# Transformer block: two gated feed-forwards, a mixer, gated embedding and norm

A Trainium2 kernel in Tile, and a series of changes to it. Each change is traced through the code, then its result is given.

The kernel takes 256 tokens of width 2048 through two gated feed-forwards around a mixer, then a gated embedding and a final norm. Weights come in the sequence of `order`; each F32 pair is split into a high and a low F32R tile, and TensorE does three matmuls per product into PSUM. In `ffn` each group with `ns` above 0 takes some weight pairs plainly and the rest through seven products of quarters and sums of quarters, which stand in the `todo` of the group before it. Side work is written as generators in `Lanes`: every `lanes.step()` advances the head of each lane by one segment, lane 0 first, so the yields fix where its instructions stand in the code. Slots of a tag are reused when all accesses of their holder are done, and dependencies follow the order of the code.

## The inputs

The reference program's inputs, by name, type and shape:

~~~text
x: float32 [1, 256, 2048]
p: float32 [1, 1, 256, 256]
ffn1_norm: float32 [1, 2048]
ffn1_w_gu: float32 [1, 2048, 11264]
ffn1_w_down: float32 [1, 5632, 2048]
mix_norm: float32 [1, 2048]
w_in: float32 [1, 2048, 7184]
dn_conv: float32 [1, 4, 3072]
dn_a_log: float32 [1, 8]
dn_dt_bias: float32 [1, 8]
dn_out_norm: float32 [1, 128]
w_out: float32 [1, 2048, 2048]
ffn2_norm: float32 [1, 2048]
ffn2_w_gu: float32 [1, 2048, 11264]
ffn2_w_down: float32 [1, 5632, 2048]
ple_norm: float32 [1, 2048]
ple_w_gate: float32 [1, 2048, 2048]
ple_w_proj: float32 [1, 256, 2048]
final_norm: float32 [2048]
~~~

## The kernel

This version passes the check below. Parts that the changes do not touch are left out, as marked.

~~~python
from contextlib import ExitStack
import numpy as np
import concourse.bass as bass
import concourse.tile as tile
from concourse import mybir
from concourse._compat import with_exitstack
from concourse.masks import make_identity
F32 = mybir.dt.float32
F32R = mybir.dt.float32r
AF = mybir.ActivationFunctionType
ALU = mybir.AluOpType
AX = mybir.AxisListType
P = 128
T = 256
D = 2048
DFF = 5632
NB = 512
KD = D // P
KF = DFF // P
H = 8
LEAD = 2
PARTS = ((0, 3), (3, 7), (7, 11))
NS = 4
NS_DOWN = tuple(3 if i1 - i0 == 4 else 2 for i0, i1 in PARTS)
W_IN_ORDER = (2, 0, 4, 3, 1, 5, 8, 10, 12, 9, 11, 13, 6, 7)
PLAIN = {"1": 2, "2": 1}
EPS = 1e-6
QSCALE = P ** -0.5
@with_exitstack
def block_kernel(ctx, tc, a, out):
    nc = tc.nc
    PSUM = bass.MemoryType.PSUM
    cp = ctx.enter_context(tc.tile_pool(name="cp", bufs=1))
    wp = ctx.enter_context(tc.tile_pool(name="wp", bufs=1))
    act = ctx.enter_context(tc.tile_pool(name="act", bufs=1))
    sm = ctx.enter_context(tc.tile_pool(name="sm", bufs=1))
    ps = ctx.enter_context(tc.tile_pool(name="ps", bufs=1, space=PSUM))
    def mm_ps(name):
        return ps.tile([P, NB], F32, tag="mm", name=name, bufs=4)
    def mx_ps(name):
        return ps.tile([P, NB], F32, tag="mx", name=name, bufs=4)
    lanes = Lanes(4)
    dr = ctx.enter_context(tc.tile_pool(name="dr", bufs=1, space=bass.MemoryType.DRAM))
    def weight_pair(src, pool=wp, bufs=3, parts=1):
        raw = wp.tile([P, 2, NB], F32, tag="raw", name="raw", bufs=4)
        hi = pool.tile([P, 2, NB], F32R, tag="whi", name="whi", bufs=bufs)
        lo = pool.tile([P, 2, NB], F32R, tag="wlo", name="wlo", bufs=bufs)
        for i in range(parts):
            j = slice(2 * i // parts, 2 * (i + 1) // parts)
            nc.sync.dma_start(out=raw[:, j, :], in_=src[:, j, :])
        for i in range(parts):
            j = slice(2 * i // parts, 2 * (i + 1) // parts)
            nc.scalar.copy(hi[:, j, :], raw[:, j, :])
            nc.vector.tensor_tensor(out=lo[:, j, :], in0=raw[:, j, :], in1=hi[:, j, :], op=ALU.subtract)
        return hi, lo
    order, split, done = [], [], [0, 0]
    def next_weights():
# ... lines 58 to 70 left out
        return split.pop(0)[1]
    def accumulate(outs, xs, nk):
        for g in range(nk // 2):
            whi, wlo = next_weights()
            for j in range(2):
                k = 2 * g + j
                xh, xl = xs(k)
                for t in range(2):
                    c = slice(t * P, (t + 1) * P)
                    st, sp = k == 0, k == nk - 1
                    nc.tensor.matmul(outs[t], xh[:, c], whi[:, j, :], start=st, stop=False)
                    nc.tensor.matmul(outs[t], xh[:, c], wlo[:, j, :], start=False, stop=False)
                    nc.tensor.matmul(outs[t], xl[:, c], whi[:, j, :], start=False, stop=sp)
            lanes.step()
    def products(ps_t, t, xs, ws, n):
        for g, (whi, wlo) in enumerate(ws):
            for j in range(2):
                k = 2 * g + j
                xh, xl = xs(k)
                c = slice(t * P, (t + 1) * P)
                nc.tensor.matmul(ps_t, xh[:, c], whi[:, j, n], start=k == 0, stop=False)
                nc.tensor.matmul(ps_t, xh[:, c], wlo[:, j, n], start=False, stop=False)
                nc.tensor.matmul(ps_t, xl[:, c], whi[:, j, n], start=False, stop=k == 2 * len(ws) - 1)
    zero = act.tile([P, NB], F32, tag="junk", name="zero", bufs=1)
    nc.vector.memset(zero[:, 0:P], 0.0)
    idle = mx_ps("idle")
    for _ in range(10):
        nc.tensor.matmul(idle[:, 0:P], zero[:, 0:P], zero[:, 0:P], start=True, stop=True)
    fill = sm.tile([P, 64], F32, tag="fill", name="fill")
    nc.gpsimd.memset(fill, 0.0)
    gains = cp.tile([P, 4, KD], F32, tag="gains", name="gains")
    nc.scalar.dma_start(out=gains, in_=a["gains"])
    h = act.tile([P, 2, D], F32, tag="h", name="h")
    ident = cp.tile([P, P], F32, tag="ident", name="ident")
    make_identity(nc, ident)
    mhalf = cp.tile([P, 2 * H], F32, tag="mhalf", name="mhalf")
    nc.vector.memset(mhalf, -0.5)
    warm = cp.tile([P, 16], F32, tag="warm", name="warm")
    nc.scalar.copy(warm, mhalf)
    def new_nT():
        hi = [act.tile([P, 4, T], F32R, tag="nTh", name="nTh", bufs=4) for _ in range(4)]
        lo = [act.tile([P, 4, T], F32R, tag="nTl", name="nTl", bufs=4) for _ in range(4)]
        return hi, lo
    def picker(hi, lo):
        return lambda k: (hi[k // 4][:, k % 4, :], lo[k // 4][:, k % 4, :])
    def split_scaled(hi, lo, src, gain):
        nc.scalar.activation(hi, src, AF.Copy, scale=gain)
        nc.vector.scalar_tensor_tensor(out=lo, in0=src, scalar=gain, in1=hi.bitcast(F32),
                                       op0=ALU.mult, op1=ALU.subtract)
    def transposed(src, dst=None):
        scr = dr.tile([P, 2, 4, P], F32, tag="scr", name="scr", bufs=2)
        tmp = [act.tile([P, 4, P], F32, tag="nat", name="tb", bufs=4) for _ in range(2)]
        for t in range(2):
            nc.vector.transpose(tmp[t].rearrange("p c (j x) -> p c j x", j=4),
                                src(t).rearrange("p (j c x) -> p c j x", j=4, c=4))
        yield
        for t in range(2):
            nc.sync.dma_start(out=scr[:, t], in_=tmp[t])
        yield
        if dst is None:
            dst = [act.tile([P, 4, P], F32, tag="nat", name="tT", bufs=4) for _ in range(2)]
        for c in range(4):
            part = slice(32 * c, 32 * c + 32)
            if isinstance(dst, list):
                for t in range(2):
                    nc.sync.dma_start(out=dst[t][part], in_=scr[:, t, c, :].rearrange("(q x) i -> x q i", q=4))
            else:
                nc.sync.dma_start(out=dst[part], in_=scr[:, :, c, :].rearrange("(q x) t i -> x t q i", q=4))
        yield
        yield
        return dst
    def norm_block_behind(nT, which, j, tmp):
        hi, lo = nT
        yield
        tT = tmp()
        yield from transposed(lambda t: h[:, t, block(j)], tT)
        for kk in range(4):
            split_scaled(*(n[j][:, kk, :].rearrange("p (t q y) -> p (t q) y", t=2, q=4) for n in (hi, lo)),
                         tT[:, :, :, 32 * kk:32 * kk + 32].rearrange("p t q y -> p (t q) y"),
                         gains[:, which, 4 * j + kk:4 * j + kk + 1])
            if kk == 1:
                yield
    def norm_block(nT, which, j, tmp, lane=0):
        if j < 3:
            lanes.add(lane, norm_block_behind(nT, which, j, tmp))
            return
        hi, lo = nT
        for kk in range(2):
            tr = mx_ps("tr_n")
            for q in range(2):
                k = 4 * j + 2 * kk + q
                for t in range(2):
                    nc.tensor.transpose(tr[:, q * T + t * P:q * T + (t + 1) * P],
                                        h[:, t, k * P:(k + 1) * P], ident)
            for q in range(2):
                k = 4 * j + 2 * kk + q
                split_scaled(hi[j][:, 2 * kk + q, :], lo[j][:, 2 * kk + q, :],
                             tr[:, q * T:(q + 1) * T], gains[:, which, k:k + 1])
    def sumsq(stat, t, c, col):
        n = c.stop - c.start
        junk = act.tile([P, NB], F32, tag="junk", name="junk", bufs=1)
        nc.scalar.activation(junk[:, 0:n], h[:, t, c], AF.Square, accum_out=stat[:, t, col:col + 1])
    def block(j):
        return slice(j * NB, (j + 1) * NB)
    def new_stat():
        st = sm.tile([P, 2, 5], F32, tag="stat", name="stat", bufs=2)
        nc.vector.memset(st, 0.0)
        return st
    def rstd(stat, t=None):
        st, n = (stat, 2) if t is None else (stat[:, t:t + 1, :], 1)
        r = sm.tile([P, n], F32, tag="rstd", name="rstd", bufs=2)
        nc.vector.tensor_reduce(out=r, in_=st, axis=AX.X, op=ALU.add)
        nc.vector.tensor_scalar(out=r, in0=r, scalar1=1.0 / D, scalar2=EPS, op0=ALU.mult, op1=ALU.add)
        r2 = sm.tile([P, n], F32, tag="rstd2", name="rstd2", bufs=2)
        nc.gpsimd.tensor_tensor(out=r2, in0=r, in1=mhalf[:, 0:n], op=ALU.pow)
        return r2
    current, sides = [None], {}
    class Group:
        def __init__(self, kind, part, src, quarters, ns, bank, nb=0):
            self.kind, self.part, self.src, self.ns, self.nb, self.bank = kind, part, src, ns, nb, bank
            self.quarters, self.raw = quarters, {}
            self.last = part == len(PARTS) - 1
            self.banks = self.follower = None
            self.plain = [(b, g) for b in range(2) for g in range(ns, len(src[0]))]
            if kind == "dn" and nb == 0:
                self.plain.sort(key=lambda x: x[1] >= len(src[0]) - 2)
            self.sums = self.all_sums()
        def new_banks(self):
            new = mx_ps if self.bank else mm_ps
            self.banks = [new(x) for x in (("d0", "d1") * 2 if self.kind == "dn" else ("g0", "g1", "u0", "u1"))]
        def load(self, j, b):
            self.raw[j, b] = raw = current[0].tile([P, NS, NB], F32, tag=self.home[j, b], name="R")[:, 0:self.ns]
            self.queue.dma_start(out=raw, in_=self.quarters[b][j])
        def loads(self, last=None):
            free = [last.home[q] for q in ((0, 1), (1, 0), (0, 0), (1, 1))] if last else ["R0", "R1", "R2", "R3"]
            self.queue = nc.gpsimd if last else nc.sync
            use = (0, 0), (0, 1), (1, 1), (1, 0)
            self.home = dict(zip(use, free))
            return [("load", lambda q=q: self.load(*q)) for q in use]
        def all_sums(self):
            fp = current[0]
            def halved(j, b):
                w = self.raw[j, b]
                hi = fp.tile([P, NS, NB], F32R, tag="shi", name="shi", bufs=2)[:, 0:self.ns]
                lo = fp.tile([P, NS, NB], F32R, tag="slo", name="slo", bufs=2)[:, 0:self.ns]
                nc.scalar.copy(hi, w)
                nc.vector.tensor_tensor(out=lo, in0=w, in1=hi, op=ALU.subtract)
                return hi, lo
            def add(x, y):
                nc.vector.tensor_tensor(out=self.raw[x], in0=self.raw[x], in1=self.raw[y], op=ALU.add)
            def add_loaded(x, y):
                nc.gpsimd.dma_start(out=self.raw[x], in_=self.quarters[y[1]][y[0]], accum_op=ALU.add)
            for i, q in enumerate(((0, 0), (0, 0), (0, 0), (0, 1), (1, 0), (0, 0), (1, 1))):
                ws = halved(*q)
                if i == 0:
                    add((0, 0), (0, 1))
                    add_loaded((0, 1), (1, 1))
                elif i == 1:
# ... lines 229 to 232 left out
        def product(self, i):
# ... lines 234 to 238 left out
            for g in range(self.ns):
                xh, xl = sides[self.kind](i, g)
                st, sp = i < 4 and g == 0, i < 4 and g == self.ns - 1
                nc.tensor.matmul(out, xh, whi[:, g, :], start=st, stop=False, skip_group_check=True)
                nc.tensor.matmul(out, xh, wlo[:, g, :], start=False, stop=False, skip_group_check=True)
                nc.tensor.matmul(out, xl, whi[:, g, :], start=False, stop=sp, skip_group_check=True)
            def add(out, x, op):
                part = act.tile([P, NB], F32, tag="nat", name="part", bufs=4)
                nc.scalar.copy(part, x)
                nc.vector.tensor_tensor(out=out, in0=out, in1=part, op=op)
# ... lines 249 to 254 left out
    def plan(n):
        def sources(name, blk):
            q, pairs = a[name + "q"][blk], a[name][blk]
            return [q[:, :, g, :].rearrange("j p n -> p j n") for g in range(q.shape[2])] + \
                [pairs[g] for g in range(pairs.shape[0])], q
        groups = []
        for p, (i0, i1) in enumerate(PARTS):
            for i in range(i0, i1):
                plain = PLAIN[n]
                if i < plain:
                    src = [([a[f"w_gu{n}0"][2 * i + b][g] for g in range(KD // 2)], None) for b in range(2)]
                else:
                    src = [sources("w_gu" + n, 2 * (i - plain) + b) for b in range(2)]
                groups.append(Group("gu", p, [x[0] for x in src], [x[1] for x in src], NS if i >= plain else 0,
                                    len(groups) % 2))
            for nb in (0, 2):
                src = [sources(f"w_down{n}{p}", nb + b) for b in range(2)]
                groups.append(Group("dn", p, [x[0] for x in src], [x[1] for x in src], NS_DOWN[p], len(groups) % 2, nb))
        if n == "1":
            groups[0].plain.sort(key=lambda x: x[1])
        made, carried = [], []
        for i, group in enumerate(groups):
            group.follower = follower = groups[i + 1] if i + 1 < len(groups) else None
            after = groups[i + 2] if i + 2 < len(groups) else None
            n_plain = len(group.plain)
            at, loads, carried = [], {0: carried}, []
            if follower is not None and follower.ns:
                first = 8 if not group.ns else 1 if group.kind == follower.kind else 2
                at = [min(first + j, n_plain - 1) for j in range(7)]
                if not group.ns:
                    loads.setdefault(max(at[0] - 5, 0), []).extend(follower.loads())
                if after is not None and after.ns:
                    *three, last = after.loads(follower)
                    for x, one in zip((4, 5, 6), three):
                        loads.setdefault(at[x], []).append(one)
                    carried = [last]
            todo = []
            for j, (b, g) in enumerate(group.plain):
                todo.append(("plain", (b, g)))
                order.append(("pair", group.src[b][g]))
                for x in range(7):
                    if at and at[x] == j:
                        todo.append(("seventh", x))
                        order.append(("sum", follower))
                order.extend(loads.get(j, []))
            made.append((group, todo))
        return made
    ffn_plan = {"1": plan("1")}
    order += [("pair", a["w_in"][blk][g]) for blk in W_IN_ORDER for g in range(KD // 2)]
    order += [("pair", a["w_out"][nb][g]) for nb in range(4) for g in range(KD // 2)]
    ffn_plan["2"] = plan("2")
    for nb in range(3):
        order += [("pair", a["w_pg"][nb][g]) for g in range(KD // 2)] + [("pair", a["w_pp"][nb])]
    order.append(("pair", a["w_pp"][3]))
    def halves(kind, his, los, ns, wait=0):
        for _ in range(wait):
            yield
        fp = current[0]
        sh = fp.tile([P, NS, 2, 2, P], F32R, tag="Sh", name="Sh")
        sl = fp.tile([P, NS, 2, 2, P], F32R, tag="Sl", name="Sl")
        def side(i, g):
            if i in (0, 4, 5):
                k, t = 2 * (g % 2) + (i > 0), i // 5
                c = slice(t * P, (t + 1) * P)
                return his[g // 2][:, k, c], los[g // 2][:, k, c]
            j, t = {1: (1, 1), 2: (0, 0), 3: (0, 1), 6: (1, 0)}[i]
            return sh[:, g, j, t, :], sl[:, g, j, t, :]
        sides[kind] = side
        for g0 in range(0, ns, 2):
            n = min(2, ns - g0)
            hi, lo = his[g0 // 2], los[g0 // 2]
            x = fp.tile([P, 2 * NB], F32, tag="sil", name="S")[:, 0:n * NB]
            nc.vector.tensor_tensor(out=x, in0=hi[:, 0:2 * n].bitcast(F32).rearrange("p k x -> p (k x)"),
                                    in1=lo[:, 0:2 * n].bitcast(F32).rearrange("p k x -> p (k x)"), op=ALU.add)
            xv = x.rearrange("p (g j t y) -> p g j t y", g=n, j=2, t=2)
            a11, a12, a21, a22 = (xv[:, :, j, t, :] for t in range(2) for j in range(2))
            for o, y, z, op in ((a22, a21, a22, ALU.subtract), (a21, a21, a11, ALU.subtract),
                                (a11, a22, a11, ALU.subtract), (a12, a11, a12, ALU.add)):
                nc.vector.tensor_tensor(out=o, in0=y, in1=z, op=op)
            sx = [y[:, g0:g0 + n].rearrange("p g j t y -> p (g j t y)") for y in (sh, sl)]
            nc.scalar.copy(sx[0], x)
            nc.vector.tensor_tensor(out=sx[1], in0=x, in1=sx[0], op=ALU.subtract)
            yield
    def ffn(n, nT, r, scale, next_norm, stat):
        xs = picker(*nT)
        late = callable(r)
        with tc.tile_pool(name="ffn", bufs=1) as fp:
            hTh, hTl = [], []
            def down_input(u, sil, th, tl, landing, back):
                for t in range(2):
                    nc.vector.scalar_tensor_tensor(out=sil[:, t, :], in0=u[t], scalar=r[:, t:t + 1], in1=sil[:, t, :],
                                                   op0=ALU.mult, op1=ALU.mult)
                yield
                tb = fp.tile([P, 4, 2, P], F32, tag="tT", name="tb")
                for t in range(2):
                    nc.vector.transpose(tb[:, :, t].rearrange("p c (j x) -> p c j x", j=4),
                                        sil[:, t, :].rearrange("p (j c x) -> p c j x", j=4, c=4))
                yield
                scr = dr.tile([P, 4, 2, P], F32, tag="scr2", name="scr2", bufs=2)
                nc.sync.dma_start(out=scr, in_=tb)
                for _ in range(landing):
                    yield
                tT = fp.tile([P, 4, 2, P], F32, tag="tT", name="tT")
                for c in range(4):
                    nc.sync.dma_start(out=tT[32 * c:32 * c + 32].rearrange("x q t i -> x q (t i)"),
                                      in_=scr[:, c].rearrange("(q x) t i -> x q (t i)", q=4))
                for _ in range(back):
                    yield
                for t in range(2):
                    hi, lo = (x[:, :, t * P:(t + 1) * P].rearrange("p j (q y) -> p q j y", q=4) for x in (th, tl))
                    tv = tT[:, :, t].rearrange("p q (j y) -> p q j y", j=4)
                    nc.scalar.copy(hi, tv)
                    nc.vector.tensor_tensor(out=lo, in0=tv, in1=hi, op=ALU.subtract)
            def gated(g):
                sil = fp.tile([P, 2, NB], F32, tag="sil", name="sil")
                for t in range(2):
                    nc.scalar.activation(sil[:, t, :], g[t], AF.Silu, scale=r[:, t:t + 1])
                return sil
            nxt = None
            current[0] = fp
            lanes.add(1, halves("gu", *nT, NS, 6 if late else 0))
            for group, todo in ffn_plan[n]:
                dn = group.kind == "dn"
                i0 = PARTS[group.part][0]
                if dn and group.nb and not group.last:
                    lanes.add(1, halves("gu", *nT, NS))
                elif not dn and group.follower.kind == "dn":
                    lanes.add(1, halves("dn", hTh[i0:], hTl[i0:], NS_DOWN[group.part]))
                if dn and group.last and nxt is None:
                    nxt = new_nT()
                if group.banks is None:
                    group.new_banks()
                for kind, one in todo:
                    if kind == "seventh":
                        group.follower.product(one)
                        continue
                    b, g = one
                    whi, wlo = next_weights()
                    for j in range(2):
                        k = 2 * g + j
                        xh, xl = picker(hTh, hTl)(2 * PARTS[group.part][0] * 2 + k) if dn else xs(k)
                        st, sp = not group.ns and k == 0, k == 2 * len(group.src[b]) - 1
                        for t in range(2):
                            c = slice(t * P, (t + 1) * P)
                            out = group.banks[2 * b + t]
                            nc.tensor.matmul(out, xh[:, c], whi[:, j, :], start=st, stop=False, skip_group_check=True)
                            nc.tensor.matmul(out, xh[:, c], wlo[:, j, :], start=False, stop=False, skip_group_check=True)
                            nc.tensor.matmul(out, xl[:, c], whi[:, j, :], start=False, stop=sp, skip_group_check=True)
                    lanes.step()
                    if g < len(group.src[b]) - 1:
                        continue
                    outs = group.banks[2 * b:2 * b + 2]
                    if dn:
                        nb = group.nb + b
                        for t in range(2):
                            hb = h[:, t, block(nb)]
                            nc.vector.scalar_tensor_tensor(out=hb, in0=outs[t], scalar=scale, in1=hb,
                                                           op0=ALU.mult, op1=ALU.add)
                            if group.last:
                                sumsq(stat, t, block(nb), nb)
                        if group.last:
                            norm_block(nxt, next_norm, nb, lambda x=("tT", "sil")[nb % 2]:
                                       fp.tile([P, 2, 4, P], F32, tag=x, name="tT"), nb % 2)
                            lanes.advance(nb % 2)
                    elif b == 0:
                        if not late:
                            sil = gated(outs)
                    else:
                        if late:
                            r = r()
                            sil = gated(group.banks[0:2])
                            late = False
                        th = fp.tile([P, 4, T], F32R, tag="hTh", name="hTh", bufs=max(i1 - i0 for i0, i1 in PARTS))
                        tl = fp.tile([P, 4, T], F32R, tag="hTl", name="hTl", bufs=max(i1 - i0 for i0, i1 in PARTS))
                        hTh.append(th)
                        hTl.append(tl)
                        i0, i1 = PARTS[group.part]
                        last = len(hTh) == i1
                        gen = down_input(outs, sil, th, tl, 2, (3 if i1 - i0 == 4 else 2) if last else 4)
                        next(gen)
                        lanes.add(0, gen)
                        if last:
                            lanes.advance(0)
                            lanes.advance(0)
        return nxt
    nT = new_nT()
    def load_x(k0):
        xp = act.tile([P, 2, T], F32, tag="nat", name="xT", bufs=4)
        if k0 == 0:
            nc.sync.dma_start(out=xp[:, 0, :], in_=a["xT"][:, 0, :])
            nc.scalar.dma_start(out=xp[:, 1, :], in_=a["xT"][:, 1, :])
        else:
            nc.sync.dma_start(out=xp, in_=a["xT"][:, k0:k0 + 2, :])
        for k in (k0, k0 + 1):
            split_scaled(nT[0][k // 4][:, k % 4, :], nT[1][k // 4][:, k % 4, :], xp[:, k - k0, :],
                         gains[:, 0, k:k + 1])
    stat = new_stat()
    r_first = []
    def first_loads():
        todo = [(t, j) for t in range(2) for j in range(4)]
        xs_at = {2 * k - 1 if k < 4 else k + 3: 2 * k for k in range(1, KD // 2)}
        for i in range(1, 16):
            if i in xs_at:
                load_x(xs_at[i])
            if 5 <= i < 13:
                t, j = todo[i - 5]
                nc.sync.dma_start(out=h[:, t, block(j)], in_=a["x"][t * P:(t + 1) * P, block(j)])
            if 7 <= i < 15:
                t, j = todo[i - 7]
                sumsq(stat, t, block(j), j)
            yield
        r_first.append(rstd(stat))
    load_x(0)
    lanes.add(0, first_loads())
    def r1():
        lanes.drain()
        return r_first[0]
    stat2 = new_stat()
# ... lines 473 to 475 left out
    stat = new_stat()
    nT = mixer(tc, nc, a, act, mm_ps, mx_ps, accumulate, picker, new_nT, norm_block, sumsq, block, lanes, transposed,
               nT, r, h, stat, ident, mhalf)
    r = rstd(stat)
# ... lines 480 to 482 left out
    with tc.tile_pool(name="fin", bufs=1) as fp:
        fg = fp.tile([P, D], F32, tag="fg", name="fg")
        nc.scalar.dma_start(out=fg, in_=a["final_norm"].broadcast_to([P, D]))
        ph = fp.tile([P, 2, T], F32R, tag="ph", name="ph")
        pl = fp.tile([P, 2, T], F32R, tag="pl", name="pl")
        def split_p():
            pT = act.tile([P, 2, T], F32, tag="nat", name="pT", bufs=4)
            nc.sync.dma_start(out=pT, in_=a["pT"])
            for _ in range(3):
                yield
            nc.scalar.copy(ph, pT)
            nc.vector.tensor_tensor(out=pl, in0=pT, in1=ph, op=ALU.subtract)
        lanes.add(2, split_p())
        stat = new_stat()
        hf = fp.tile([P, 2, D], F32, tag="hf", name="hf")
        xs = picker(*nT)
        def gated(e, gt, c, t, col):
            n = c.stop - c.start
            s = act.tile([P, NB], F32, tag="nat", name="sg", bufs=4)[:, 0:n]
            nc.scalar.activation(s, gt, AF.Sigmoid, scale=r[:, t:t + 1])
            nc.vector.tensor_tensor(out=s, in0=e, in1=s, op=ALU.mult)
            nc.vector.tensor_tensor(out=h[:, t, c], in0=h[:, t, c], in1=s, op=ALU.add)
            sumsq(stat, t, c, col)
            nc.vector.tensor_tensor(out=hf[:, t, c], in0=h[:, t, c], in1=fg[:, c], op=ALU.mult)
        def embed(nb):
            e = [mx_ps("e") for _ in range(2)]
            accumulate(e, lambda k: (ph[:, k, :], pl[:, k, :]), 2)
            return e
        for nb in range(3):
            gt = [mm_ps("gt") for _ in range(2)]
            accumulate(gt, xs, KD)
            e = embed(nb)
            for t in range(2):
                gated(e[t], gt[t], block(nb), t, nb)
        e = embed(3)
        ws = [weight_pair(a["w_pg"][3][g], fp, KD // 2) for g in range(KD // 2)]
        for t in range(2):
            n = NB >> t
# ... lines 521 to 525 left out
            for j in range(4):
                c = slice(j * NB, (j + 1) * NB)
                if j % 2:
                    nc.scalar.activation(hf[:, t, c], hf[:, t, c], AF.Copy, scale=rt)
                else:
                    nc.vector.tensor_scalar(out=hf[:, t, c], in0=hf[:, t, c], scalar1=rt, scalar2=None, op0=ALU.mult)
                nc.sync.dma_start(out=out[t * P:(t + 1) * P, c], in_=hf[:, t, c])
class Lanes:
    def __init__(self, n):
        self.q = [[] for _ in range(n)]
    def add(self, lane, gen):
        self.q[lane].append(gen)
    def advance(self, lane):
        if self.q[lane]:
            try:
                next(self.q[lane][0])
            except StopIteration:
                self.q[lane].pop(0)
    def step(self):
        for lane in range(len(self.q)):
            self.advance(lane)
    def drain(self):
        while any(self.q):
            self.step()
def mixer(tc, nc, a, act, mm_ps, mx_ps, accumulate, picker, new_nT, norm_block, sumsq, block, lanes, transposed,
          nT, r, h, stat, ident, mhalf):
    xs = picker(*nT)
    C64 = P // 2
    CONV, CHAIN, STICK, SYSTEM = 0, 1, 2, 3
    blocks = list(W_IN_ORDER)
    with tc.tile_pool(name="mix", bufs=1) as mp, \
            tc.tile_pool(name="dram", bufs=1, space=bass.MemoryType.DRAM) as dp:
        one = mp.tile([P, 1], F32, tag="one", name="one")
        nc.gpsimd.memset(one, 1.0)
        tri = mp.tile([P, P], F32, tag="tri", name="tri")
        nc.gpsimd.memset(tri, 1.0)
        nc.gpsimd.affine_select(out=tri, in_=tri, pattern=[[1, P]], compare_op=ALU.is_ge, fill=0.0,
                                base=0, channel_multiplier=-1)
        nc.gpsimd.memset(tri[0:C64, C64:P], 0.0)
        conv = mp.tile([P, 3 * H, 4], F32, tag="conv", name="conv")
        nc.scalar.dma_start(out=conv, in_=a["conv"])
        onorm = mp.tile([P, P], F32, tag="onorm", name="onorm")
        nc.scalar.dma_start(out=onorm, in_=a["dn_out_norm"].broadcast_to([P, P]))
        alog = mp.tile([P, H], F32, tag="alog", name="alog")
        nc.scalar.dma_start(out=alog, in_=a["a_log"].broadcast_to([P, H]))
        dtb = mp.tile([P, H], F32, tag="dtb", name="dtb")
        nc.scalar.dma_start(out=dtb, in_=a["dt_bias"].broadcast_to([P, H]))
        Z = mp.tile([P, H, P], F32, tag="Z", name="Z")
        nc.gpsimd.memset(Z, 0.0)
        X = mp.tile([P, H, C64], F32, tag="X", name="X")
        nc.gpsimd.memset(X, 0.0)
        def natural(blk):
            assert blk == blocks.pop(0)
            o = [mm_ps("pj") for _ in range(2)]
            accumulate(o, xs, KD)
            return o
        def to_sbuf(o, dst=None):
            res = []
            for t in range(2):
                s = dst[t] if dst else act.tile([P, NB], F32, tag="nat", name="nat", bufs=4)
                nc.scalar.activation(s, o[t], AF.Copy, scale=r[:, t:t + 1])
                res.append(s)
            return res
        def transpose_pair(nat, pr):
            tr = mx_ps("tr_p")
            for q in range(2):
                for t in range(2):
                    nc.tensor.transpose(tr[:, q * T + t * P:q * T + (t + 1) * P],
                                        nat[t][:, (2 * pr + q) * P:(2 * pr + q + 1) * P], ident)
            return tr
        def transpose4(name, src):
            tr = mx_ps(name)
            for c in range(4):
                nc.tensor.transpose(tr[:, c * P:(c + 1) * P], src(c), ident)
            return tr
        def bc(x):
            return x.rearrange("p (c o) -> p c o", o=1).broadcast_to([P, 4, P])
        def v3(x):
            return x.rearrange("p (c e) -> p c e", c=4)
        def s2(name):
            return mp.tile([P, NB], F32, tag="s2", name=name, bufs=4)
        def w4(name, dt=F32):
            return mp.tile([P, 4 * T], dt, tag="w4", name=name, bufs=6)
        def small(name):
            return mp.tile([P, 2, H], F32, tag=name, name=name)
        xa, beta, nbeta, g, tmp = small("xa"), small("beta"), small("nbeta"), small("g"), small("tmp")
        sB, eG, eT = small("sB"), small("eG"), small("eT")
        cs = mp.tile([P, 3, 2, H], F32, tag="cs", name="cs")
        gc, g1, g2 = cs[:, 0], cs[:, 1], cs[:, 2]
        decayed = []
        def decay_and_beta():
            wab = mp.tile([P, KD, 16], F32, tag="sol", name="wabr")
# ... lines 618 to 620 left out
            wpad = mp.tile([P, 4, P], F32R, tag="s2", name="wpad", bufs=4)
            nc.vector.memset(wpad.bitcast(F32), 0.0)
            abT_ps = mx_ps("abT")
            for k in range(KD + 2):
                if k >= 2:
                    xh, xl = xs(k - 2)
                    w = wpad[:, (k - 2) % 4, :]
                    nc.tensor.matmul(abT_ps[:, 0:T], w, xh, start=k == 2, stop=False)
                    nc.tensor.matmul(abT_ps[:, 0:T], w, xl, start=False, stop=k == KD + 1)
                if k < KD:
                    w = wpad[:, k % 4, :]
                    nc.scalar.copy(w[:, 0:16], wab[:, k, :])
# ... lines 633 to 642 left out
            ab = mp.tile([P, 2, 16], F32, tag="ab", name="ab")
# ... lines 644 to 653 left out
            ea = mp.tile([P, H], F32, tag="ea", name="ea")
# ... lines 655 to 663 left out
            gflat = g.rearrange("p t h -> p (t h)")
            nc.tensor.matmul(cs_ps[:, 0:16], tri, gflat, start=True, stop=True)
            nc.tensor.matmul(cs_ps[:, 16:32], one[0:C64].broadcast_to([C64, P]), gflat[0:C64], start=True, stop=True)
            cs2_ps = mx_ps("cs2")
# ... lines 668 to 680 left out
        fill = mp.tile([P, 88], F32, tag="fill", name="fill")
        nc.gpsimd.memset(fill, 0.0)
        knq = [[mp.tile([P, 4, 2, P], F32, tag="kq", name="knq", bufs=4) for _ in range(2)] for _ in range(2)]
        kdec = [mp.tile([P, NB], F32, tag="kd", name="kdec", bufs=2) for _ in range(2)]
        vn_ = [w4("v").rearrange("p (t x) -> p t x", t=2) for _ in range(2)]
        rq = [mp.tile([P, 8], F32, tag="rq", name="rq", bufs=2) for _ in range(2)]
        ready = [0, 0]
        def rnorm(tr, ss, t):
            for c in range(4):
                junk = act.tile([P, NB], F32, tag="junk", name="junk", bufs=1)
                nc.scalar.activation(junk[:, 0:P], tr[:, c * P:(c + 1) * P], AF.Square,
                                     accum_out=ss[:, t * 4 + c:t * 4 + c + 1])
        def inv_sqrt(ss, dst):
            nc.vector.tensor_scalar(out=dst, in0=ss, scalar1=EPS, scalar2=None, op0=ALU.add)
            nc.gpsimd.tensor_tensor(out=dst, in0=dst, in1=mhalf[:, 0:8], op=ALU.pow)
        def conv_silu(nat, part, hg):
            y = mp.tile([P, 4 * T + P], F32, tag="cT", name="cT", bufs=4)[:, 0:4 * T]
# ... lines 698 to 724 left out
            else:
                ss = mp.tile([P, 8], F32, tag="ss", name="ss", bufs=2)
# ... lines 727 to 745 left out
        def dn_block(part, hg):
            nat = to_sbuf(natural(2 * part + hg))
            lanes.add(CONV, conv_silu(nat, part, hg))
        o_nat = [mp.tile([P, 2, NB], F32, tag="onat", name="onat", bufs=2) for _ in range(2)]
        systems, solved, chain_done = {}, [False, False], [False, False]
        def system(hg):
# ... lines 752 to 769 left out
            AT = w4("AT").rearrange("p (t c i) -> p t c i", t=2, c=4)
# ... lines 771 to 784 left out
            N = dec.rearrange("p t c i -> p (t c) i")
            sc = dp.tile([H, 4, 32, 32], F32, tag="sc", name="sc", bufs=2)
# ... lines 787 to 791 left out
            L = mp.tile([P, 4 * T], F32, tag="lt", name="L")
            nc.sync.dma_start(out=L, in_=sc.rearrange("x b j i -> (x b) (j i)")
                              .rearrange("q (o n) -> q o n", o=1).broadcast_to([32, 4, 1024]))
            sol = mp.tile([P, 8, 32], F32, tag="sol", name="sol")
# ... lines 796 to 799 left out
        def chain(hg):
# ... lines 801 to 807 left out
            for i in range(1, 32):
                pm = mp.tile([P, 8, 32], F32, tag="pm", name="pm")
# ... lines 810 to 814 left out
            sc2 = dp.tile([H, 4, 32, 32], F32, tag="sc2", name="sc2", bufs=2)
# ... lines 816 to 856 left out
            def each(pst, lhs, rhs):
                for c in range(4):
                    cc = slice(c * P, (c + 1) * P)
                    nc.tensor.matmul(pst[:, cc], lhs(c), rhs[:, cc], start=True, stop=True)
# ... lines 861 to 867 left out
            S = s2("S")
# ... lines 869 to 875 left out
            R = s2("R")
# ... lines 877 to 890 left out
            coef = mp.tile([P, 8], F32, tag="coef", name="coef", bufs=2)
# ... lines 892 to 910 left out
        def sb_transposed(nat, dst, part, hg):
            if part == 0:
                parts = yield from transposed(lambda t: nat[t])
                qv = dst.rearrange("p (c t q y) -> p t q c y", c=4, t=2, q=4)
                for t in range(2):
                    nc.scalar.copy(qv[:, t], parts[t].rearrange("p q (c y) -> p q c y", c=4))
            else:
                yield from transposed(lambda t: nat[t], dst.rearrange("p (t q x) -> p t q x", t=2, q=4))
            sb_ready[hg] += 1
        def sb_block(part, hg):
            full = mp.tile([P, 4 * T], F32, tag="sb", name="sb", bufs=6)
            o = natural(8 + 2 * part + hg)
            (sq, sk, sv)[part].append(full)
            if part < 2:
                lanes.add(CONV, sb_transposed(to_sbuf(o), full, part, hg))
            else:
                to_sbuf(o, [full[:, t * NB:(t + 1) * NB] for t in range(2)])
                sb_ready[hg] += 1
        sbT = ([], [])
        def stick_a(hd):
# ... lines 931 to 936 left out
            st = mp.tile([P, 3, P + T], F32, tag="cT", name="st", bufs=4)
# ... lines 938 to 951 left out
        def stick_b(st):
            at = mx_ps("at")
            for b in range(3):
                nc.tensor.transpose(at[:, b * P:(b + 1) * P], st[:, 0, b * P:(b + 1) * P], ident)
            nc.scalar.copy(st[:, 1], at[:, 0:P + T])
        def stick_c(hd, st):
            hg, c = hd // 4, hd % 4
            aT = st[:, 1]
            o = mx_ps("so")
            nc.tensor.matmul(o[:, 0:T], sv[hg][:, c * P:(c + 1) * P], aT[:, 0:T], start=True, stop=False)
            nc.tensor.matmul(o[:, P:T], sv[hg][:, NB + c * P:NB + (c + 1) * P], aT[:, T:T + P], start=False, stop=True)
            hi, lo = sbT[0][hg][:, c, :], sbT[1][hg][:, c, :]
            nc.scalar.copy(hi, o[:, 0:T])
            nc.vector.tensor_tensor(out=lo, in0=o[:, 0:T], in1=hi, op=ALU.subtract)
        def stick():
            while not chain_done[0] or 1 not in systems:
                yield
            for part in range(2):
                sbT[part].append(mp.tile([P, 4, T], F32R, tag="kq", name="sbT", bufs=4))
# ... lines 971 to 984 left out
        def gate(y, hg):
# ... lines 986 to 989 left out
            yT = mp.tile([P, 4 * T + P], F32, tag="cT", name="yT", bufs=4)[:, 0:4 * T] \
                .rearrange("p (t q x) -> p t q x", t=2, q=4)
            yield from transposed(lambda t: y[t], yT)
            if hg == 0:
                th, tl = (mp.tile([P, 4 * T], F32R, tag="sb", name="dnT", bufs=6)
                          .rearrange("p (c x) -> p c x", c=4) for _ in range(2))
            else:
                th, tl = (mp.tile([P, 4, T], F32R, tag="kq", name="dnT", bufs=4) for _ in range(2))
# ... lines 998 to 1014 left out
        for hg in range(2):
            zp = natural(6 + hg)
            y = [act.tile([P, NB], F32, tag="nat", name="zg", bufs=4) for _ in range(2)]
# ... lines 1018 to 1021 left out
        def pick(k):
            oT, hg = ((dnT, 0), (sbT, 0), (sbT, 1), (dnT, 1))[k // 4]
            while len(oT[0]) <= hg or oT is sbT and lanes.q[STICK]:
                lanes.step()
            return oT[0][hg][:, k % 4, :], oT[1][hg][:, k % 4, :]
        for nb in range(4):
# ... lines 1028 to 1033 left out
            norm_block(nxt, 2, nb, lambda: mp.tile([P, 4 * T + P], F32, tag="cT", name="tT", bufs=4)[:, 0:4 * T]
                       .rearrange("p (t q x) -> p t q x", t=2, q=4))
    return nxt
def _blocks(w, cols=NB):
    k, n = w.shape
    return np.ascontiguousarray(w.reshape(k // 256, 2, P, n // cols, cols).transpose(3, 0, 2, 1, 4))
def _parted(m, name, b, ns):
    m[name + "q"] = np.ascontiguousarray(b[:, :ns].transpose(0, 3, 2, 1, 4))
    m[name] = np.ascontiguousarray(b[:, ns:])
# ... lines 1043 to 1074 left out
def kernel(**inputs):
# ... lines 1076 to 1079 left out
    for name, v in _layout(inputs).items():
        arrays[f"in_{name}"] = v
        aps[name] = nc.dram_tensor(f"in_{name}", v.shape, mybir.dt.from_np(v.dtype), kind="ExternalInput").ap()
    out = nc.dram_tensor("out_dram", (T, D), F32, kind="ExternalOutput").ap()
# ... lines 1084 to 1088 left out
~~~

## The check

Each version is built for the chip and then run in the instruction-level simulator with its race detector on. The run must end, and the outputs must be finite and agree with the reference within bounds. A version can fail by a data race (a PSUM bank conflict among them), a semaphore race, a deadlock, NaN or inf, wrong values, a read of memory that it has not written, or a refusal by the build. The simulator fills memory that was never written with NaN and refuses most reads of bytes that still belong to an earlier tile. Tile gives a tile its slot at its first write; tiles of one tag take their slots in the order in which the code first writes them, while other ready work may be reordered; a deadlock over slots is found when the kernel is built.

## Change 1, to the kernel above

~~~diff
--- before.py
+++ after.py
@@ -340,25 +340,23 @@
         late = callable(r)
         with tc.tile_pool(name="ffn", bufs=1) as fp:
             hTh, hTl = [], []
-            def down_input(u, sil, th, tl, landing, back):
+            def down_input(u, sil, th, tl, before, behind):
                 for t in range(2):
                     nc.vector.scalar_tensor_tensor(out=sil[:, t, :], in0=u[t], scalar=r[:, t:t + 1], in1=sil[:, t, :],
                                                    op0=ALU.mult, op1=ALU.mult)
-                yield
+                for _ in range(before):
+                    yield
                 tb = fp.tile([P, 4, 2, P], F32, tag="tT", name="tb")
                 for t in range(2):
                     nc.vector.transpose(tb[:, :, t].rearrange("p c (j x) -> p c j x", j=4),
                                         sil[:, t, :].rearrange("p (j c x) -> p c j x", j=4, c=4))
-                yield
                 scr = dr.tile([P, 4, 2, P], F32, tag="scr2", name="scr2", bufs=2)
-                nc.sync.dma_start(out=scr, in_=tb)
-                for _ in range(landing):
-                    yield
+                nc.gpsimd.dma_start(out=scr, in_=tb)
                 tT = fp.tile([P, 4, 2, P], F32, tag="tT", name="tT")
                 for c in range(4):
-                    nc.sync.dma_start(out=tT[32 * c:32 * c + 32].rearrange("x q t i -> x q (t i)"),
-                                      in_=scr[:, c].rearrange("(q x) t i -> x q (t i)", q=4))
-                for _ in range(back):
+                    nc.gpsimd.dma_start(out=tT[32 * c:32 * c + 32].rearrange("x q t i -> x q (t i)"),
+                                        in_=scr[:, c].rearrange("(q x) t i -> x q (t i)", q=4))
+                for _ in range(behind):
                     yield
                 for t in range(2):
                     hi, lo = (x[:, :, t * P:(t + 1) * P].rearrange("p j (q y) -> p q j y", q=4) for x in (th, tl))
@@ -413,9 +411,8 @@
                             if group.last:
                                 sumsq(stat, t, block(nb), nb)
                         if group.last:
-                            norm_block(nxt, next_norm, nb, lambda x=("tT", "sil")[nb % 2]:
-                                       fp.tile([P, 2, 4, P], F32, tag=x, name="tT"), nb % 2)
-                            lanes.advance(nb % 2)
+                            norm_block(nxt, next_norm, nb, lambda: fp.tile([P, 2, 4, P], F32, tag="tT", name="tT"))
+                            lanes.advance(0)
                     elif b == 0:
                         if not late:
                             sil = gated(outs)
@@ -430,12 +427,11 @@
                         hTl.append(tl)
                         i0, i1 = PARTS[group.part]
                         last = len(hTh) == i1
-                        gen = down_input(outs, sil, th, tl, 2, (3 if i1 - i0 == 4 else 2) if last else 4)
+                        gen = down_input(outs, sil, th, tl, *((0, 4 if i1 - i0 == 4 else 3) if last else (2, 7)))
+                        if last:
+                            lanes.finish(0, 2)
                         next(gen)
-                        lanes.add(0, gen)
-                        if last:
-                            lanes.advance(0)
-                            lanes.advance(0)
+                        lanes.add(2 * (len(hTh) % 2), gen)
         return nxt
     nT = new_nT()
     def load_x(k0):
@@ -544,6 +540,10 @@
     def step(self):
         for lane in range(len(self.q)):
             self.advance(lane)
+    def finish(self, *lanes):
+        for lane in lanes:
+            while self.q[lane]:
+                self.advance(lane)
     def drain(self):
         while any(self.q):
             self.step()
~~~

The change moves the `scr2` round trip of `down_input` to the gpsimd queue, alternates its generators between lanes 0 and 2, drains both before a part's last one, and puts every `norm_block` in lane 0. Two things are to be checked: whether each `tT` tile is last read before another lane's `tb` needs its slot, and whether `halves` reads `his[0]` and `his[1]` only after their splits are issued.

With `before` 2 and `behind` 7, the split that last reads `tT` is the ninth advance after `next(gen)`. A group with `ns` 4 makes 8 steps, so the split falls in step 1 of the second group after; the next generator writes `tb` on its second advance, step 2 of that group. In part (3, 7) lane 2 splits `hTh[4]`, the `his[1]` of `halves`, at step 1 of the last group, and `halves` reads it at step 2. Both places hold in the code's order.

`his[0]` breaks in `ffn_plan["2"]`, where `PLAIN` is 1. Block 0 has `len(hTh)` 1, so lane 2; block 1's group gives it eight advances, and its split falls in step 1 of block 2's group. `step` runs lane 1 before lane 2, so `S` reads `hTh[0]` before the split writes it.

`S` waits for the one `sil` slot, held by block 1's `sil`. That waits for its transposes into `tb`, which wait for the one `tT` slot, held by block 0's `tT`. That waits for block 0's split, which waits for the read by `S`.

Verdict: it deadlocks.

Result: the version deadlocked.

~~~text
DeadlockException: Deadlock detected!
Tile S_10494 (needed by I-10495, InstTensorTensor from kernel.py::327) is waiting for a slot of tag 'sil' of pool 'ffn' (bufs=1); all of that tag's slots are held by sil_10297.
Tile R_10637 (needed by I-10638, InstDMACopy from kernel.py::203) is waiting for a slot of tag 'R2' of pool 'ffn' (bufs=1); all of that tag's slots are held by R_10364.
Tile R_10697 (needed by I-10698, InstDMACopy from kernel.py::203) is waiting for a slot of tag 'R3' of pool 'ffn' (bufs=1); all of that tag's slots are held by R_10322.
Tile R_10705 (needed by I-10706, InstDMACopy from kernel.py::203) is waiting for a slot of tag 'R1' of pool 'ffn' (bufs=1); all of that tag's slots are held by R_10400.
[cut]
~~~

## Change 2, to the kernel above

~~~diff
--- before.py
+++ after.py
@@ -340,25 +340,23 @@
         late = callable(r)
         with tc.tile_pool(name="ffn", bufs=1) as fp:
             hTh, hTl = [], []
-            def down_input(u, sil, th, tl, landing, back):
+            def down_input(u, sil, th, tl, before, behind):
                 for t in range(2):
                     nc.vector.scalar_tensor_tensor(out=sil[:, t, :], in0=u[t], scalar=r[:, t:t + 1], in1=sil[:, t, :],
                                                    op0=ALU.mult, op1=ALU.mult)
-                yield
+                for _ in range(before):
+                    yield
                 tb = fp.tile([P, 4, 2, P], F32, tag="tT", name="tb")
                 for t in range(2):
                     nc.vector.transpose(tb[:, :, t].rearrange("p c (j x) -> p c j x", j=4),
                                         sil[:, t, :].rearrange("p (j c x) -> p c j x", j=4, c=4))
-                yield
                 scr = dr.tile([P, 4, 2, P], F32, tag="scr2", name="scr2", bufs=2)
-                nc.sync.dma_start(out=scr, in_=tb)
-                for _ in range(landing):
-                    yield
+                nc.gpsimd.dma_start(out=scr, in_=tb)
                 tT = fp.tile([P, 4, 2, P], F32, tag="tT", name="tT")
                 for c in range(4):
-                    nc.sync.dma_start(out=tT[32 * c:32 * c + 32].rearrange("x q t i -> x q (t i)"),
-                                      in_=scr[:, c].rearrange("(q x) t i -> x q (t i)", q=4))
-                for _ in range(back):
+                    nc.gpsimd.dma_start(out=tT[32 * c:32 * c + 32].rearrange("x q t i -> x q (t i)"),
+                                        in_=scr[:, c].rearrange("(q x) t i -> x q (t i)", q=4))
+                for _ in range(behind):
                     yield
                 for t in range(2):
                     hi, lo = (x[:, :, t * P:(t + 1) * P].rearrange("p j (q y) -> p q j y", q=4) for x in (th, tl))
@@ -413,9 +411,8 @@
                             if group.last:
                                 sumsq(stat, t, block(nb), nb)
                         if group.last:
-                            norm_block(nxt, next_norm, nb, lambda x=("tT", "sil")[nb % 2]:
-                                       fp.tile([P, 2, 4, P], F32, tag=x, name="tT"), nb % 2)
-                            lanes.advance(nb % 2)
+                            norm_block(nxt, next_norm, nb, lambda: fp.tile([P, 2, 4, P], F32, tag="tT", name="tT"))
+                            lanes.advance(0)
                     elif b == 0:
                         if not late:
                             sil = gated(outs)
@@ -430,12 +427,12 @@
                         hTl.append(tl)
                         i0, i1 = PARTS[group.part]
                         last = len(hTh) == i1
-                        gen = down_input(outs, sil, th, tl, 2, (3 if i1 - i0 == 4 else 2) if last else 4)
+                        gen = down_input(outs, sil, th, tl, *((0, 4 if i1 - i0 == 4 else 3) if last else (2, 7)))
+                        if last:
+                            while lanes.q[0]:
+                                lanes.advance(0)
                         next(gen)
                         lanes.add(0, gen)
-                        if last:
-                            lanes.advance(0)
-                            lanes.advance(0)
         return nxt
     nT = new_nT()
     def load_x(k0):
~~~

The change issues the `scr2` round trip on the gpsimd queue, changes the waits of `down_input`, drains lane 0 before a part's last generator, and puts every `norm_block` in lane 0 under tag `tT`. Two things are to be checked: whether the queued generators write `his[1]` and `los[1]` before `halves` reads them, and whether `sil` slots can be released in the order `halves` and `gated` claim them.

A generator that is not a part's last has nine yields, so it splits on the ninth advance after `next(gen)`. In part (3, 7) block 3's generator takes the 8 steps of block 4's group and step 1 of block 5's. Block 4's takes steps 2 to 8 there and steps 1 and 2 of block 6's group. `halves` reads `hTh[4]`, its `his[1]`, in that step 2, and `step` runs lane 0 before lane 1, so the split stands first. In `ffn_plan["2"]` block 0 splits in step 1 of block 2's group, again ahead of lane 1's read.

In block 6's group the claims of `sil` are `S`, `S`, then `gated` after step 4. Block 5's `sil` holds the slot until its transposes into `tb`, issued at step 4. Those need the `tT` slot, which block 4's split frees at step 2, and that split needs nothing from `S`. The transposes can therefore run while the first `S` waits.

The last generator splits at step 4 or 3 of the down group, ahead of index 6 or 4, the first reader. The norm generators take seven advances each in lane 0; the third's last two fall in steps 4 and 5 of the next `accumulate`, ahead of pairs 4 and 5, which read its block.

Verdict: it passes the check.

Result: the version passed the check.

## Change 3, on top of change 2

~~~diff
--- before.py
+++ after.py
@@ -344,8 +344,7 @@
                 for t in range(2):
                     nc.vector.scalar_tensor_tensor(out=sil[:, t, :], in0=u[t], scalar=r[:, t:t + 1], in1=sil[:, t, :],
                                                    op0=ALU.mult, op1=ALU.mult)
-                for _ in range(before):
-                    yield
+                yield
                 tb = fp.tile([P, 4, 2, P], F32, tag="tT", name="tb")
                 for t in range(2):
                     nc.vector.transpose(tb[:, :, t].rearrange("p c (j x) -> p c j x", j=4),
@@ -429,10 +428,9 @@
                         last = len(hTh) == i1
                         gen = down_input(outs, sil, th, tl, *((0, 4 if i1 - i0 == 4 else 3) if last else (2, 7)))
                         if last:
-                            while lanes.q[0]:
-                                lanes.advance(0)
+                            lanes.finish(0, 2)
                         next(gen)
-                        lanes.add(0, gen)
+                        lanes.add(2 * (len(hTh) % 2), gen)
         return nxt
     nT = new_nT()
     def load_x(k0):
@@ -541,6 +539,10 @@
     def step(self):
         for lane in range(len(self.q)):
             self.advance(lane)
+    def finish(self, *lanes):
+        for lane in lanes:
+            while self.q[lane]:
+                self.advance(lane)
     def drain(self):
         while any(self.q):
             self.step()
~~~

The change gives `down_input` one fixed yield before its transpose, alternates generators between lanes 0 and 2, and adds `Lanes.finish` to drain both before a part's last generator. Two things are to be checked: whether a part's last `th` and `tl` are written before the down group's final pairs read them, and whether generators in the two lanes never need the `tT` slot at once.

A part's last generator now has 1 + `behind` yields: five in a part of four blocks, four in a part of three. `next(gen)` stops at the first, so the split comes at step 5 or step 4 of the down group. Its `plain` is sorted with the last two pairs of each `b` at the end: index 6 of ten, or index 4 of eight, is the first to read the last `th` and `tl`. Both stand behind the split.

Every other generator has eight yields. It issues `tb` and `tT` at step 1 of the next group and splits at step 8, and a group makes at least 8 steps. The next generator is queued after that step, in the other lane, and writes its `tb` one step later. So lanes 0 and 2 together hold one generator, and the `tT` slot has one user.

`halves` starts at step 1 of a part's last group, when the blocks of `his` that it reads are split. Blocks 1, 5 and 9 have even `len(hTh)`, so lane 0 transposes their `sil` ahead of lane 1's `S`.

Verdict: it passes the check.

Result: the version passed the check.

## Change 4, on top of change 2

~~~diff
--- before.py
+++ after.py
@@ -363,6 +363,7 @@
                     tv = tT[:, :, t].rearrange("p q (j y) -> p q j y", j=4)
                     nc.scalar.copy(hi, tv)
                     nc.vector.tensor_tensor(out=lo, in0=tv, in1=hi, op=ALU.subtract)
+                yield
             def gated(g):
                 sil = fp.tile([P, 2, NB], F32, tag="sil", name="sil")
                 for t in range(2):
@@ -411,8 +412,9 @@
                             if group.last:
                                 sumsq(stat, t, block(nb), nb)
                         if group.last:
-                            norm_block(nxt, next_norm, nb, lambda: fp.tile([P, 2, 4, P], F32, tag="tT", name="tT"))
-                            lanes.advance(0)
+                            norm_block(nxt, next_norm, nb, lambda x=("tT", "sil")[nb % 2]:
+                                       fp.tile([P, 2, 4, P], F32, tag=x, name="tT"), nb % 2)
+                            lanes.advance(nb % 2)
                     elif b == 0:
                         if not late:
                             sil = gated(outs)
@@ -427,12 +429,12 @@
                         hTl.append(tl)
                         i0, i1 = PARTS[group.part]
                         last = len(hTh) == i1
-                        gen = down_input(outs, sil, th, tl, *((0, 4 if i1 - i0 == 4 else 3) if last else (2, 7)))
-                        if last:
-                            while lanes.q[0]:
-                                lanes.advance(0)
+                        gen = down_input(outs, sil, th, tl, 2, (3 if i1 - i0 == 4 else 2) if last else 4)
                         next(gen)
                         lanes.add(0, gen)
+                        if last:
+                            lanes.advance(0)
+                            lanes.advance(0)
         return nxt
     nT = new_nT()
     def load_x(k0):
~~~

The change adds a trailing yield to `down_input`, restores two-lane `norm_block` with tags `tT` and `sil`, and restores the shorter waits and two advances for a part's last generator. Two things are to be checked: whether lane 0 is empty when the last generator is advanced, so its `th` and `tl` precede their readers, and whether the `sil` slot is released for `halves` before `gated` needs it.

A generator that is not a part's last now has 2 + 4 + 1 yields: `tb` and `tT` on its second advance, the split on its sixth, the end on its seventh. Groups make at least 8 steps, so lane 0 is empty at step 8, when the next generator is made. The part's last is therefore the head of the lane, and its two `lanes.advance(0)` calls issue `tb`, `scr` and `tT`. With `behind` 3 it splits at step 3 of the down group, with 2 at step 2; the first readers of its `th` and `tl` are index 6 and index 4.

In a part's last group the one `sil` slot goes from the previous block's `sil` to the `S` tiles (steps 1 and 2, in part (0, 3) step 1 alone), then to `gated` after step 4. The previous block's transposes stand at step 2, behind the first `S`. They need the `tT` slot, whose earlier tile was split at step 6 of the previous group, and nothing from `S`. So they run while `S` waits, and free the slot. `his[1]`, which is read in the parts of four blocks, was split in the previous group too, and each `S` is last read in its own advance.

Verdict: it passes the check.

Result: the version passed the check.

## Change 5, on top of change 2

~~~diff
--- before.py
+++ after.py
@@ -363,6 +363,7 @@
                     tv = tT[:, :, t].rearrange("p q (j y) -> p q j y", j=4)
                     nc.scalar.copy(hi, tv)
                     nc.vector.tensor_tensor(out=lo, in0=tv, in1=hi, op=ALU.subtract)
+                yield
             def gated(g):
                 sil = fp.tile([P, 2, NB], F32, tag="sil", name="sil")
                 for t in range(2):
~~~

The change adds one yield at the end of `down_input`, after the split into `th` and `tl`, so each generator holds lane 0 for one more step. Two things are to be checked: whether the second generator of a four-block part writes `his[1]` and `los[1]` before `halves` reads them, and whether each `sil` is transposed in time for the slot's next claim by `gated`.

With the extra yield a generator still splits on its ninth advance after `next(gen)`, but leaves lane 0 on the tenth. In part (3, 7) block 3's takes the 8 steps of block 4's group and steps 1 and 2 of block 5's. Block 4's takes steps 3 to 8 there, so its ninth advance is step 3 of block 6's group. `halves` in lane 1 reads `hTh[4]`, its `his[1]`, at step 2, before the split that writes it.

Block 4's `sil` is transposed at step 4 of block 5's group, ahead of the `gated` that follows. Block 5's is transposed at step 6 of block 6's group, while `S` asks for the slot at step 1.

The first `S` waits for the one `sil` slot, held by block 5's `sil`. That waits for its transposes into `tb`, which wait for the one `tT` slot, held by block 4's `tT`. That waits for block 4's split, which writes `hTh[4]` and so waits for the second `S` to read it. The second `S` takes its slot after the first. The circle is closed.

Verdict: it deadlocks.

Result: the version deadlocked.

~~~text
DeadlockException: Deadlock detected!
Tile stat_9697 (needed by I-9698, InstMemset from kernel.py::177) is waiting for a slot of tag 'stat' (without tag= or offset=, a tile's tag is its name) of pool 'sm' (bufs=2); all of that tag's slots are held by stat_116, stat_5476.
Tile S_2747 (needed by I-2748, InstTensorTensor from kernel.py::327) is waiting for a slot of tag 'sil' of pool 'ffn' (bufs=1); all of that tag's slots are held by sil_2550.
Tile R_2897 (needed by I-2898, InstDMACopy from kernel.py::203) is waiting for a slot of tag 'R0' of pool 'ffn' (bufs=1); all of that tag's slots are held by R_2617.
Tile R_2973 (needed by I-2974, InstDMACopy from kernel.py::203) is waiting for a slot of tag 'R2' of pool 'ffn' (bufs=1); all of that tag's slots are held by R_2575.
[cut]
~~~

## Change 6, to the kernel above

~~~diff
--- before.py
+++ after.py
@@ -284,10 +284,8 @@
                 if not group.ns:
                     loads.setdefault(max(at[0] - 5, 0), []).extend(follower.loads())
                 if after is not None and after.ns:
-                    *three, last = after.loads(follower)
-                    for x, one in zip((4, 5, 6), three):
-                        loads.setdefault(at[x], []).append(one)
-                    carried = [last]
+                    for x, one in zip((5, 6, 7, 7), after.loads()):
+                        loads.setdefault(at[x] if x < 7 else min(at[6] + 1, n_plain - 1), []).append(one)
             todo = []
             for j, (b, g) in enumerate(group.plain):
                 todo.append(("plain", (b, g)))
@@ -304,7 +302,7 @@
     order += [("pair", a["w_out"][nb][g]) for nb in range(4) for g in range(KD // 2)]
     ffn_plan["2"] = plan("2")
     for nb in range(3):
-        order += [("pair", a["w_pg"][nb][g]) for g in range(KD // 2)] + [("pair", a["w_pp"][nb])]
+        order += [("pair", a["w_pp"][nb])] + [("pair", a["w_pg"][nb][g]) for g in range(KD // 2)]
     order.append(("pair", a["w_pp"][3]))
     def halves(kind, his, los, ns, wait=0):
         for _ in range(wait):
~~~

The change loads the group after the follower into `R0` to `R3` on the sync queue at other steps, and lists each `w_pp` pair before its block's `w_pg` pairs in `order`. Two things are to be checked: whether each `R` slot's last use by the follower's sums precedes its reload, and whether `order` matches the sequence in which the `accumulate` calls of the final phase take weights.

At each `j` the list `order` receives the pair, then the sums, then the loads. `after.loads()` maps (0, 0), (0, 1), (1, 1), (1, 0) to `R0` to `R3`, the same homes as the follower's. `R0` is reloaded behind sum 5, where (0, 0) is halved for the last time; `R1` behind sum 6, with (0, 1) halved at sum 3. `R2` and `R3` come later still, or at the same `j` behind the sum. A load also waits for its slot, so this place holds.

`next_weights()` takes no argument and returns `split.pop(0)[1]`, so the sequence in `order` alone decides which weights a caller gets. For each `nb` below 3 the final phase calls `accumulate(gt, xs, KD)`, which takes 8 pairs, then `embed(nb)`, which takes one. `order` now gives `w_pp[nb]` and then eight of `w_pg[nb]`.

So `gt` multiplies pair 0 by `w_pp[nb]` and pairs 1 to 7 by `w_pg[nb][0]` to `[6]`, and `embed` gets `w_pg[nb][7]`. All pairs are [P, 2, NB], so nothing is refused. Columns 0 to 1535 of `h` receive wrong finite values.

Verdict: it gives wrong values.

Result: the version gave wrong values.

~~~text
output 0 (1, 256, 2048): relative error 3.578e-01 (under 2e-2 is asked for); farthest at (0, 242, 1527): 36.43067932128906 for -28.865461349487305
~~~
